# A change to a kernel

A Trainium2 kernel in raw Bass. Each change is traced through the code before it is run; then its result is given, and at the end why.

## The inputs

From the reference program:

~~~python
D_MODEL = 1024
BATCH = 1
SEQ = 256
DEPTH = 1
CTX_LEN = 256
GRID_W = 64
D_MIX = 1024
HEAD_DIM = 64
N_Q_HEADS = 8
N_KV_HEADS = 2
Q_PER_KV = N_Q_HEADS // N_KV_HEADS
D_ATTN = N_Q_HEADS * HEAD_DIM
D_KV = N_KV_HEADS * HEAD_DIM
N_GM_GROUPS = 8
GM_GROUP_DIM = 64
D_GM = N_GM_GROUPS * GM_GROUP_DIM
CHUNK = 128
Q_BLOCK = 128
D_IN = D_ATTN + 2 * D_KV + 2 * D_GM
ROPE_THETA = 10000.0
N_EXPERTS = 16
CAPACITY_FACTOR = 2
EXPERT_FF = 2048
EPS = 1e-6
DEPTH_2 = 2
QBLOCK = 128
WINDOW = 128
MLA_HEADS = D_MODEL // 128
MLA_Q_RANK = D_MODEL // 4
MLA_KV_RANK = D_MODEL // 8
MLA_NOPE = 64
MLA_ROPE = 32
MLA_V = 64
SWA_HEADS = D_MODEL // 128
SWA_KV_HEADS = SWA_HEADS // 4
SWA_HEAD_DIM = 64
FOX_HEADS = D_MODEL // 64
FOX_HEAD_DIM = 64
FOX_WIDTH = FOX_HEADS * FOX_HEAD_DIM
FORGET_BIAS_INIT = 2.0
EVEN_WIDTH = MLA_HEADS * MLA_V + SWA_HEADS * SWA_HEAD_DIM
ODD_SPLITS = (FOX_WIDTH, FOX_WIDTH, FOX_WIDTH, FOX_HEADS, FOX_WIDTH)
N_EVEN = (DEPTH_2 + 1) // 2
def setup_inputs(seed=0):
    out = dict(first_inputs(seed))
    for name, value in second_inputs(seed + 1).items():
        if name != "x":
            out[name + "_2"] = value
    return out
def setup_inputs(seed=0):
    import zlib
    import numpy as np
    out = dict(_drawn_inputs(seed))
    spreads = {}
    factors = {'q_gain': 8.0,
     'k_gain': 8.0,
     'v_gain': 3.978,
     'b_s': 4.162,
     'e_g_in_2': 3.283,
     'e_g_q_a_2': 8.0,
     'e_g_kv_a_2': 5.902,
     'e_sinks_2': 16.164,
     'o_g_in_2': 8.0,
     'o_b_f_2': 8.0}
    for name, (base, spread) in spreads.items():
        noise = np.random.default_rng([zlib.crc32(name.encode()), seed]).standard_normal(out[name].shape)
        drawn = base * np.exp(spread * noise) if base else spread * noise
        out[name] = __import__('jax').numpy.asarray(drawn.astype(out[name].dtype))
    for name, factor in factors.items():
        out[name] = (out[name] * factor).astype(out[name].dtype)
    return out
~~~

## The kernel

This version passes the check below. Parts that the changes do not touch are left out, as marked.

~~~python
from contextlib import ExitStack
import numpy as np
import concourse.bass as bass
from concourse import mybir
F32 = mybir.dt.float32
I32 = mybir.dt.int32
F32R = mybir.dt.float32r
ACT = mybir.ActivationFunctionType
ALU = mybir.AluOpType
AX = mybir.AxisListType
P = 128
D = 1024
T = 256
# ... lines 14 to 24 left out
S_RT, S_QG, S_KG, S_SINK, S_BF, S_WR, S_WF, S_END = np.cumsum([K_END, 107, 64, 64, 8, 16, 128, 128]).tolist()
# ... lines 26 to 54 left out
    def take(self, *args, **kw):
        return self
# ... lines 57 to 62 left out
    def mark(self, *names):
        self.n += 1
        for name in names:
            self.events[name] = (self.sem, self.n)
        return self.sem, 1
    def wait_ge(self, *names):
        for name in names:
            if name is None:
                continue
            sem, value = self.events.get(name, (None, 0)) if isinstance(self.e, Blank) else self.events[name]
            if self.passed.get(id(sem), 0) < value:
                self.passed[id(sem)] = value
                self.e.wait_ge(sem, value)
    def settle(self, instruction, *names):
        instruction.then_inc(*self.mark(*names))
        self.passed[id(self.sem)] = self.n
        self.e.wait_ge(self.sem, self.n)
class Banks:
    def __init__(self):
        self.of, self.was = {}, {}
        self.reset()
    def reset(self):
        self.turn, self.held, self.tenant = {}, set(), {}
    def take(self, key, group, hold=False):
        i = self.turn.get(group, 0)
        while group[i % len(group)] in self.held:
            i += 1
        self.turn[group] = i + 1
        b = group[i % len(group)]
        self.of[key] = b
        self.was[key] = ("out", self.tenant[b]) if b in self.tenant else None
        self.tenant[b] = key
        if hold:
            self.held.add(b)
        return b
# ... lines 98 to 102 left out
def body(ctx, nc, A, kin, out):
# ... lines 104 to 109 left out
    banks = Banks()
# ... lines 111 to 113 left out
    PS = ctx.enter_context(nc.psum_tensor("PS", [P, 8, 512], F32))
    def sb(name, *shape, dt=F32):
        return ctx.enter_context(nc.sbuf_tensor(name, [P, *shape], dt))
    KC = sb("KC", S_END)
    ident = KC[:, K_ID:K_ID + 128]
    tri = KC[:, K_TRI:K_TRI + 128]
    cmask = KC[:, K_CM:K_CM + 256]
# ... lines 121 to 127 left out
    X = sb("X", 2, D)
# ... lines 129 to 132 left out
    sinkb = KC[:, S_SINK:S_SINK + 8]
    bfb = KC[:, S_BF:S_BF + 16]
    bst = SG[:, 1, 0:512].rearrange("p (m i) -> p m i", m=4)
    XT = X[:].rearrange("p t (k q) -> p (t k) q", k=4)
    RT = KC[:, S_RT:S_RT + 107]
# ... lines 138 to 145 left out
    S = sb("S", SC)
# ... lines 147 to 149 left out
    def reg(off, *shape, of=S):
        n = int(np.prod(shape))
        assert off + n <= SC, (off, n)
        v = of[:, off:off + n]
        if len(shape) > 1:
            names = "abcd"[:len(shape)]
            v = v.rearrange("p (" + " ".join(names) + ") -> p " + " ".join(names),
                            **{k: s for k, s in zip(names, shape)})
        return v
    stn = [0]
    def col(n=1):
        stn[0] += n
        assert stn[0] <= 500
        return st[:, stn[0] - n:stn[0]]
# ... lines 164 to 169 left out
    ALL6 = (0, 1, 2, 3, 4, 5)
# ... lines 171 to 176 left out
    place, hilo, unit_sem, unit_of = {}, {}, {}, []
# ... lines 178 to 180 left out
    def unit(key, src, k, w, slot, hslot=None, off=0, hoff=0, share=None):
# ... lines 182 to 196 left out
        place[key] = view(ring[:, slot, :] if slot < NSLOT else reg(LENT[slot], SLOT), off, k, w)
# ... lines 198 to 233 left out
    for n, (key, w) in enumerate(later):
# ... lines 235 to 238 left out
    def used(key):
        return None if key is None else ("used", key)
# ... lines 241 to 244 left out
    c_gmix, c_gffn, c_ge, c_go = [RT[:, 8 * i:8 * i + 8] for i in (2, 3, 4, 5)]
    c_bmod, c_qa, c_kva, c_gf = RT[:, 48:96], RT[:, 96:98], RT[:, 98:99], RT[:, 99:107]
    XC = reg(6144, 2, D)
# ... lines 248 to 265 left out
    QN = reg(6144, 2, 512)
# ... lines 267 to 277 left out
    mx1, nm1, sm1 = col(16), col(16), col(16)
# ... lines 279 to 286 left out
    part = reg(13832, 256)
# ... lines 288 to 296 left out
    BIA = reg(14336, 8, 256)
# ... lines 298 to 325 left out
    HE = (regr(4096, 8, 256), extra(0, 8))
# ... lines 327 to 338 left out
    QK = reg(2048, 2, 8, 96)
    KM = reg(8192, 2, 8, 96)
    VM = reg(9728, 2, 8, 64)
    QMT = reg(10752, 8, 256)
# ... lines 343 to 350 stand in the diff
    KQR = regr(15488, 16)
    rs4 = col(2)
    HO = (regr(0, 8, 256), extra(0, 8))
    fl = col(32).rearrange("p (t h) -> p t h", t=2)
    F1, F2, F3, F4, F5 = [reg(14336 + 32 * i, 2, 16) for i in range(5)]
    QF = reg(2048, 8, 256)
# ... lines 357 to 363 stand in the diff
    def products(key, h, kk, wc, hc, swap=False):
        wh, wl = [w[:, kk, wc] for w in hilo[key]]
        hh, hl = h[0][:, kk, hc], h[1][:, kk, hc]
        return [(wh, hh), (wl, hh), (wh, hl)] if swap else [(hh, wh), (hh, wl), (hl, wh)]
    def out_of(i):
        return ("out", i)
    def hi_piece(act, key, c):
        hi, dst = hilo[key][0], place[key]
        step = max(1, hi.shape[1] // 4)
        act.wait_ge(("load", key))
        if hi_before[key] is not None and hi_before[key] != key:
            act.wait_ge(used(hi_before[key]))
        act.e.activation(hi[:, c:c + step, :], dst[:, c:c + step, :], ACT.Copy).then_inc(*act.mark(("hi", key, c)))
    def lo_piece(lane, key, c):
# ... lines 378 to 385 stand in the diff
    def hi_all(act, key):
        for c in pieces_of(key):
            hi_piece(act, key, c)
    def lo_all(lane, key):
        for c in pieces_of(key):
            lo_piece(lane, key, c)
    def transposes(pe, key, group, pieces, parts=P):
        b = banks.take(key, group)
        pe.wait_ge(banks.was[key])
        for i, in_ in enumerate(pieces):
            t = pe.e.transpose(PS[0:parts, b, 128 * i:128 * i + 128], in_, ident)
        t.then_inc(*pe.mark(key))
    def project(pe, key, ukey, h, tile, width, ks=range(8), o=0, final=False, first=()):
        b = banks.take(key, ALL6)
        pe.wait_ge(banks.was[key])
        for k in ks:
            pe.wait_ge(("split", ukey, k), first[k] if first else None)
            for n, (l_, r_) in enumerate(products(ukey, h, k, slice(o, o + width), slice(128 * tile, 128 * tile + 128))):
                m = pe.e.matmul(PS[:, b, 0:width], l_, r_, start=(k == ks[0] and n == 0), stop=(k == ks[-1] and n == 2))
        m.then_inc(*pe.mark(key, *([used(ukey)] if final else [])))
    def straight(pe, key, ukey, h, n2, final=False, ks=range(8), first=None):
        b = banks.take(key, ALL6)
        pe.wait_ge(banks.was[key])
        for nn in range(2):
            n = 2 * n2 + nn
            for k in ks:
                pe.wait_ge(("split", ukey, k), (first, k) if first else None)
                for m_, (l_, r_) in enumerate(products(ukey, h, k, slice(128 * n, 128 * n + 128), slice(0, 256), swap=True)):
                    m = pe.e.matmul(PS[:, b, 256 * nn:256 * nn + 256], l_, r_, start=(k == ks[0] and m_ == 0),
                                    stop=(k == ks[-1] and m_ == 2))
        m.then_inc(*pe.mark(key, *([used(ukey)] if final else [])))
    def copy_out(lane, key, dst, src, *names):
        if lane.name == "dve":
            lane.e.tensor_copy(dst, src).then_inc(*lane.mark(out_of(key), *names))
        else:
            lane.e.activation(dst, src, ACT.Copy).then_inc(*lane.mark(out_of(key), *names))
# ... lines 422 to 425 left out
    def rope(dve, name, dst1, dst2, x1, x2, c1, s2, s1, c2, tmp):
# ... lines 427 to 431 left out
        dve.e.tensor_tensor(dst1, dst1, tmp[0], ALU.subtract)
        dve.wait_ge((name, "d"))
# ... lines 434 to 443 stand in the diff
            nk = 128 * (i + 1)
            per = 512 // nk
            base = 8 * part if isinstance(part, int) else 0
            for h0 in range(base, base + 8, 2 * per):
                steps.append(dict(part=part, i=i, nk=nk, bank=m, first=h0 == base, last=h0 + 2 * per == base + 8,
                                  heads=[list(range(h0 + r, h0 + r + 2 * per, 2)) for r in range(2)]))
# ... lines 450 to 455 stand in the diff
        q = 2 * n + r - number
        return (a, "pv", q // 2, q % 2) if q >= 0 else None
    def columns(step, r, per_row):
        hs = step["heads"][r]
        return slice(per_row * step["i"] + hs[0], per_row * step["i"] + hs[-1] + 1, 2)
# ... lines 461 to 463 left out
    def values_flipped(pe, a, step, n, pt, number, value):
# ... lines 465 to 470 left out
        if step["first"]:
            pe.wait_ge(banks.was[o])
        nt = step["nk"] // 128
        for hh in range(len(step["heads"][0])):
            for s in range(nt):
                c = 128 * (nt * hh + s)
                for r in range(2):
                    h = step["heads"][r][hh]
                    m = pe.e.matmul(PS[64 * (h % 2):64 * (h % 2) + 64, b, 128 * (h % 8 // 2):128 * (h % 8 // 2) + 128],
                                    value(s, h), pt[(2 * n + r) % number][:, c:c + 128], start=s == 0, stop=s == nt - 1)
# ... lines 481 to 512 stand in the diff
        t.then_inc(*act.mark((a, "e", n, r)))
    def divide(dve, a, step, n, r, p, sm, cols, sinks=False):
        nk = step["nk"]
        dve.wait_ge((a, "e", n, r))
        if sinks:
            dve.settle(dve.e.tensor_tensor(sm[:, cols], sm[:, cols], esk[:, cols], ALU.add))
        dve.settle(dve.e.reciprocal(sm[:, cols], sm[:, cols]))
        for q in range(len(step["heads"][r])):
            c = slice(q * nk, q * nk + nk)
            i_ = cols.start + q * cols.step
            t = dve.e.tensor_scalar(p[:, c], p[:, c], sm[:, i_:i_ + 1], None, ALU.mult)
        t.then_inc(*dve.mark((a, "p", n, r)))
# ... lines 525 to 533 left out
        half = step["part"] if a == "o" else int(step["part"] == "swa")
# ... lines 535 to 537 left out
        hi, lo = [d[:, 4 * half:4 * half + 4, c] for d in dst]
# ... lines 539 to 550 left out
        for half in halves:
# ... lines 552 to 571 left out
    def gate_act(act, a, halves, splits):
        more = [(u, c) for u in splits for c in pieces_of(u)]
        for x, half in enumerate(halves):
            for y in range(8):
                n2, q = y // 4, y % 4
                if q == 3:
                    act.wait_ge(("gpre", a, half, n2))
                    d = SGT[:, 4 * half + 2 * n2:4 * half + 2 * n2 + 2, :]
                    v = PS[:, banks.of["gates", a, half, n2], :].rearrange("p (n t) -> p n t", n=2)
                    act.e.activation(v, d, ACT.Tanh, scale=0.5).then_inc(*act.mark(("tanh", a, half, n2)))
                if x == 1 and y < 4:
                    hi_piece(act, *more[y])
                yield
        for u, c in more[4:]:
            hi_piece(act, u, c)
            yield
    def gate_dve(dve, a, halves, late):
        for half in halves:
            for y in range(8):
                n2, q = y // 4, y % 4
                if q == 3:
                    dve.wait_ge(("gates", a, half, n2), ("rb", a))
                    v = PS[:, banks.of["gates", a, half, n2], :].rearrange("p (n t) -> p n t", n=2)
                    d = SGT[:, 4 * half + 2 * n2:4 * half + 2 * n2 + 2, :]
                    dve.e.tensor_tensor(d, v, bc(RB[:, 0, :], [P, 2, 256], 1), ALU.mult).then_inc(
                        *dve.mark(("gpre", a, half, n2)))
                    late.append((half, n2))
                yield
    def gate_finish(dve, a, late):
        while late:
            half, n2 = late.pop()
            key = ("gates", a, half, n2)
            dve.wait_ge(("tanh", a, half, n2))
            v = PS[:, banks.of[key], :].rearrange("p (n t) -> p n t", n=2)
            d = SGT[:, 4 * half + 2 * n2:4 * half + 2 * n2 + 2, :]
            dve.e.scalar_tensor_tensor(out=d, in0=v, scalar=1.0, in1=d, op0=ALU.add, op1=ALU.mult).then_inc(
                *dve.mark(("gate", a, half, n2), out_of(key)))
    def turn(side):
        next(side, None)
    def rest(side):
        for _ in side:
# ... lines 613 to 625 left out
        for key, src in unit_of:
# ... lines 627 to 629 left out
    def pe_program(pe):
# ... lines 631 to 686 left out
        for n2 in range(2):
# ... lines 688 to 750 left out
        side = beside()
# ... lines 752 to 799 left out
        for n2 in range(4):
# ... lines 801 to 925 left out
        for n2 in range(2):
# ... lines 927 to 940 left out
        pe.wait_ge(banks.was["vst"])
# ... lines 942 to 944 left out
        m.then_inc(*pe.mark("vst", used(("e", "kvs"))))
# ... lines 946 to 950 left out
        transposes(pe, "vs", ALL6, [VST[:, 128 * i:128 * i + 128] for i in range(2)])
        for i in range(2):
# ... lines 953 to 965 stand in the diff
                for r in range(2):
                    banks.take(("e", "s", n, r), ALL6)
                for r in range(2):
                    pe.wait_ge(banks.was["e", "s", n, r])
                if step["part"] == "swa":
                    pe.wait_ge(out_of(("qst", 0)), out_of(("qst", 1)), out_of("kst"))
                else:
                    pe.wait_ge(*[out_of((name, hp)) for name in ("QMT", "KMT") for hp in range(4)])
                for hh in range(len(step["heads"][0])):
                    for r in range(2):
                        h, b, c = step["heads"][r][hh], banks.of["e", "s", n, r], hh * nk
                        if step["part"] == "swa":
                            m = pe.e.matmul(PS[:, b, c:c + nk], QST[64 * r:64 * r + 64, h // 2, 128 * i:128 * i + 128],
                                            KST[64 * r:64 * r + 64, h // 4, 0:nk], start=True, stop=True)
                        else:
# ... lines 981 to 995 stand in the diff
                    values_flipped(pe, "e", A2[n - 1], n - 1, A2_PT, 2,
                                   lambda s, h: VS[:, s, 64 * (h // 4):64 * (h // 4) + 64])
                else:
                    pe.wait_ge(out_of(("kvup", 1, 1)))
# ... lines 1000 to 1010 stand in the diff
        pe.wait_ge(banks.was["ms4"], "sq4")
# ... lines 1012 to 1017 left out
        for n2 in range(2):
            straight(pe, ("q1", n2), ("o", "q1"), HO, n2, final=n2 == 1)
        for n2 in range(2):
# ... lines 1021 to 1025 left out
        pe.e.matmul(PS[:, b, 16:32], ones, F1[:, 0, :], start=False, stop=True).then_inc(*pe.mark("cumulated"))
        b = banks.take("flT", ALL6)
        pe.wait_ge(banks.was["flT"], out_of("cumulated"))
        for i in range(2):
            m = pe.e.transpose(PS[0:16, b, 128 * i:128 * i + 128], fl[:, i, :], ident)
        m.then_inc(*pe.mark("flT"))
        for n2 in range(2):
            straight(pe, ("k1", n2), ("o", "k1"), HO, n2, final=n2 == 1)
        for h in range(2):
            for i in range(2):
                project(pe, ("vf", h, i), ("o", f"v{h}"), HO, i, 512, final=i == 1)
# ... lines 1037 to 1046 stand in the diff
                for r in range(2):
                    banks.take(("o", "s", n, r), ALL6)
                for r in range(2):
                    pe.wait_ge(banks.was["o", "s", n, r])
                for hh in range(len(step["heads"][0])):
                    for r in range(2):
                        h, b, c, r0 = step["heads"][r][hh], banks.of["o", "s", n, r], hh * nk, 64 * r
                        pe.e.matmul(PS[:, b, c:c + nk], QF[r0:r0 + 64, h // 2, 128 * i:128 * i + 128],
                                    KF[r0:r0 + 64, h // 2, 0:nk], start=True, stop=False)
# ... lines 1056 to 1062 stand in the diff
                    pe.wait_ge(("o", "p", n - 1, r))
                    transposes(pe, ("o", "t", n - 1, r), ALL6,
# ... lines 1065 to 1079 stand in the diff
        for m_ in range(2):
            for q in range(4):
# ... lines 1082 to 1085 left out
        m.then_inc(*pe.mark((key, "part")))
        b2 = banks.take(key, ALL6)
        pe.wait_ge(banks.was[key], out_of((key, "part")))
# ... lines 1089 to 1091 left out
    def dve_program(dve):
# ... lines 1093 to 1259 left out
        side = beside()
        def maxima(n):
            i, hn = A1[n]
            for g in range(2):
# ... lines 1264 to 1267 left out
                dve.e.tensor_scalar(nm1[:, c], mx1[:, c], -0.125, None, ALU.mult).then_inc(*dve.mark((1, "nm", n, g)))
        maxima(0)
        for n in range(9):
            if n:
# ... lines 1272 to 1278 stand in the diff
                    idx = 8 * i + 4 * g + hn
                    c = slice(idx, idx + 1)
                    dve.wait_ge((1, "e", n, g))
# ... lines 1282 to 1287 stand in the diff
        rest(side)
        outputs_low(1)
        lo_piece(dve, ("out1", 1), 2)
        dve.stage("router")
        for n2 in range(1, 4):
            x1_add(n2, True)
        dve.wait_ge("shift")
        copy_out(dve, "shift", bbs, PS[:, banks.of["shift"], 0:16])
        for n2 in range(4):
# ... lines 1297 to 1362 left out
            dve.settle(dve.e.tensor_scalar(EQ[m], PS[:, banks.of["row", e_], 0:256], slotc, None, ALU.is_equal))
            if e_ >= 2:
                dve.wait_ge(("scatter", e_ - 2))
            dve.e.tensor_tensor(GT[m], PS[:, banks.of["row", e_], 256:512], EQ[m], ALU.mult).then_inc(
                *dve.mark(("gt", e_), out_of(("row", e_))))
# ... lines 1368 to 1418 left out
        for n2 in range(2):
# ... lines 1420 to 1442 left out
        for i in range(2):
            for o, w, h0, hn in ((0, 480, 0, 5), (480, 288, 5, 3)):
# ... lines 1445 to 1447 left out
                dve.wait_ge(("qk", i, o))
# ... lines 1449 to 1454 left out
        dve.e.tensor_tensor(QK[:, :, :, 80:96], QK[:, :, :, 80:96], qt2[1], ALU.add).then_inc(*dve.mark("qk"))
        for i in range(2):
            dve.wait_ge("kp")
# ... lines 1458 to 1463 stand in the diff
            turn(side)
        for dst, name in ((QMT, "QMT"), (KMT, "KMT")):
            for hp in (1, 3):
# ... lines 1467 to 1498 stand in the diff
        rest(side)
        gate_finish(dve, "e", late)
        gated(dve, None, "e", A2[-1], OT, ("product", "low"))
        def residual(name, i, h):
            c = slice(512 * h, 512 * h + 512)
            dve.wait_ge((name, h, i))
            dve.e.tensor_tensor(X[:, i, c], PS[:, banks.of[name, h, i], :], X[:, i, c], ALU.add).then_inc(
                *dve.mark(out_of((name, h, i))))
        def x3_add(n2, half):
            key = ("out2", n2, half)
            dve.wait_ge(key, "x2" if half else ("x3a", n2))
            v = XT[:, 2 * n2:2 * n2 + 2, :]
# ... lines 1511 to 1527 stand in the diff
        dve.e.tensor_scalar(rs4, PS[:, banks.of["ms4"], 0:2], EPS, None, ALU.add).then_inc(*dve.mark("ms4 eps", out_of("ms4")))
# ... lines 1529 to 1533 left out
        for n2 in range(2):
            straight_out("q0", n2, QF[:, 0:4, :], "o")
        dve.wait_ge(("forget", "part"))
# ... lines 1537 to 1557 left out
        for n2 in range(2):
            straight_out("q1", n2, QF[:, 4:8, :], "o")
        lo_all(dve, ("o", "k1"))
        for n2 in range(2):
# ... lines 1562 to 1566 left out
            dve.settle(dve.e.tensor_scalar(NC_[r:r + 16], PS[0:16, banks.of["flT"], 0:256], -8.0, None, ALU.mult))
            t = dve.e.scalar_tensor_tensor(out=NC_[r + 32:r + 48], in0=PS[0:16, banks.of["flT"], 0:256], scalar=-8.0,
                                           in1=NC_[0:16].bitcast(F32), op0=ALU.mult, op1=ALU.subtract)
        t.then_inc(*dve.mark(out_of("flT")))
        lo_all(dve, ("o", "v0"))
        for n2 in range(2):
            straight_out("k1", n2, KF[:, 4:8, :], "o")
        lo_all(dve, ("o", "v1"))
        for h in range(2):
# ... lines 1576 to 1578 left out
            lo_all(dve, ("o", f"g{h}"))
# ... lines 1580 to 1610 stand in the diff
        rest(side)
        gate_finish(dve, "o", late)
# ... lines 1613 to 1627 stand in the diff
    MAG = 12582912.0
    PI_ = 3.1415925
    def angles(dve):
# ... lines 1631 to 1637 left out
        for n, (quarter, shift) in enumerate(((0.25, float(np.pi / 2)), (0.0, 0.0))):
            r_ = rcs[:, n, :, :]
# ... lines 1640 to 1648 left out
    def act_program(act):
# ... lines 1650 to 1658 left out
        def mod_row(g, before=None):
# ... lines 1660 to 1687 left out
        for n2 in range(2):
# ... lines 1689 to 1724 left out
        side = beside()
# ... lines 1726 to 1748 left out
        for n2 in range(4):
            act.wait_ge(("x1", n2), ("sqa", 2) if n2 == 3 else None)
            dst = sqa if n2 == 0 else sq2[(n2 - 1) % 2]
            act.e.activation(dst.rearrange("p (k t) -> p k t", k=2), XT[:, 2 * n2:2 * n2 + 2, :], ACT.Square,
                             scale=float(D) ** -0.5).then_inc(*act.mark(("sq", n2)))
# ... lines 1754 to 1760 left out
        for i in range(2):
# ... lines 1762 to 1774 stand in the diff
            act.wait_ge(("xe", q, 0))
            for k in range(4):
                t = act.e.activation(expert_rows(k, e0, e1), PS[:, banks.of["xe", q, 0], w * k:w * k + w], ACT.Identity,
                                     bias=ab[:, 5, k:k + 1], scale=ab[:, 4, k:k + 1])
# ... lines 1779 to 1818 left out
        for kk in range(3):
            g_ = c_qa[:, kk:kk + 1] if kk < 2 else c_kva
            act.wait_ge(("ct", kk))
            act.e.activation(CT[0][:, kk, :], PS[:, banks.of["ct", kk], 0:256], ACT.Identity, bias=0.0,
                             scale=g_).then_inc(*act.mark(("ct hi", kk)))
        act.wait_ge("vst", ("rcs", 0), ("rcs", 1))
        copy_out(act, "vst", VST, PS[:, banks.of["vst"], 0:256], "vst rows")
        for i in range(2):
            for o, w, h0, hn in ((0, 480, 0, 5), (480, 288, 5, 3)):
                v = PS[:, banks.of["qup", i, o], 0:w].rearrange("p (h d) -> p h d", d=96)
                act.wait_ge(("qup", i, o))
                act.e.activation(QK[:, i, h0:h0 + hn, 0:64], v[:, :, 0:64], ACT.Copy).then_inc(*act.mark(("qk", i, o)))
# ... lines 1831 to 1836 left out
        for i in range(2):
            for o in range(2):
                v = PS[:, banks.of["kvup", i, o], :].rearrange("p (h d) -> p h d", d=128)
                act.wait_ge(("kvup", i, o))
                act.e.activation(KM[:, i, 4 * o:4 * o + 4, 0:64], v[:, :, 0:64], ACT.Copy)
# ... lines 1842 to 1847 stand in the diff
        for dst, name in ((QMT, "QMT"), (KMT, "KMT")):
            for hp in (0, 2):
# ... lines 1850 to 1862 stand in the diff
            exponents_even(n + 1)
# ... lines 1864 to 1872 left out
        act.e.activation(KQR, quarters, ACT.Copy).then_inc(*act.mark("kq"))
        for n2 in range(4):
# ... lines 1875 to 1885 left out
        act.e.activation(F2, F2, ACT.Exp).then_inc(*act.mark("f2 exp"))
# ... lines 1887 to 1891 left out
        for h in range(2):
            act.wait_ge(("vf", h, 0), "rs4")
            act.e.activation(VF[:, 0, 512 * h:512 * h + 512], PS[:, banks.of["vf", h, 0], :], ACT.Copy,
                             scale=rs4[:, 0:1]).then_inc(*act.mark(out_of(("vf", h, 0))))
            hi_all(act, ("o", f"g{h}"))
# ... lines 1897 to 1910 stand in the diff
            exponents_odd(n + 1)
# ... lines 1912 to 1917 left out
        for i in tile_squares(ssf, "out3", 8192, "ssf"):
            act.wait_ge(("result", i))
            act.e.dma_start(out.rearrange("(t p) d -> p t d", p=P)[:, i, :], Y4[:, i, :]).then_inc(sem_of("s_out"), 16)
# ... lines 1921 to 1983 left out
        tile_rstd(rsf, ssf, "rsf", "ssf")
# ... lines 1985 to 2036 left out
SMALL = ["c", "c_ctx", "g_mix", "g_ffn", "e_g_in_2", "o_g_in_2", "b_mod", "e_g_q_a_2", "e_g_kv_a_2", "g_final", "q_gain", "k_gain",
# ... lines 2038 to 2041 left out
    cols = [np.asarray(inputs[n]).reshape(-1, P).T for n in SMALL[:10]]
# ... lines 2043 to 2045 left out
    return np.concatenate(cols, axis=1)
# ... lines 2047 to 2074 left out
~~~

## The check

Each version is built for the chip and then run in the instruction-level simulator with its race detector on. The run must end, and the outputs must be finite and agree with the reference within bounds. A version can fail by a data race, a semaphore race, a deadlock, NaN or inf, wrong values, a read of memory that it has not written, or a refusal by the build. The simulator fills memory that was never written with NaN and refuses most reads of bytes that still belong to an earlier tile.

## Change 1, to the kernel above

~~~diff
--- before.py
+++ after.py
@@ -343,8 +343,8 @@
     KMT = reg(0, 8, 256)
     SGT = SG[:].rearrange("p t (a b) -> p (t a) b", a=4)
     OT = (regr(6144, 8, 256), extra(2048, 8))
-    mx2, nm2, sm2 = [col(16) for _ in range(3)]
-    mx3, nm3, sm3 = mx1, nm1, sm1
+    nm2, sm2 = [col(16) for _ in range(2)]
+    nm3, sm3 = nm1, sm1
     esk = col(16)
     NC_ = regr(14592, 256)
     WFZ = reg(14848, 8, 32)
@@ -357,7 +357,7 @@
     KF = reg(4096, 8, 256)
     VF = reg(6144, 2, D)
     OT3 = (regr(10752, 8, 256), extra(2048, 8))
-    mx4, nm4, sm4 = [reg(15360 + 32 * i, 32) for i in range(3)]
+    nm4, sm4 = [reg(15360 + 32 * i, 32) for i in range(2)]
     g2b = reg(4096, D)
     Y4 = reg(5120, 2, D)
     ssf, rsf = col(4), col(2)
@@ -378,8 +378,13 @@
         hi, lo = hilo[key]
         step = max(1, hi.shape[1] // 4)
         lane.wait_ge(("hi", key, c))
-        lane.e.tensor_tensor(lo[:, c:c + step, :], place[key][:, c:c + step, :], hi[:, c:c + step, :].bitcast(F32),
-                             ALU.subtract).then_inc(*lane.mark(*[("split", key, n) for n in range(c, c + step)]))
+        if lane.name == "pool":
+            parts = [(slice(n, n + 1), slice(o, o + 256)) for n in range(c, c + step) for o in range(0, hi.shape[2], 256)]
+        else:
+            parts = [(slice(c, c + step), slice(0, hi.shape[2]))]
+        for k, w in parts:
+            t = lane.e.tensor_tensor(lo[:, k, w], place[key][:, k, w], hi[:, k, w].bitcast(F32), ALU.subtract)
+        t.then_inc(*lane.mark(*[("split", key, n) for n in range(c, c + step)]))
     def pieces_of(key):
         k = hilo[key][0].shape[1]
         return range(0, k, max(1, k // 4))
@@ -434,10 +439,12 @@
         dve.e.tensor_tensor(dst2, dst2, tmp[1], ALU.add).then_inc(*dve.mark(name))
     A1 = [(i, n) for i in range(2) for n in range(4)]
     GROUPS = ((0, 1), (1, 4), (4, 8), (8, 12), (12, 16))
-    A2_PB = [reg(o, 512) for o in (2048, 2560, 3072, 9216)]
+    A2_PB = [reg(o, 512) for o in (6144, 6656, 3072, 9216, 2048, 2560)]
     A2_PT = [reg(8192, 512), reg(8704, 512)]
     A3_PB = [reg(8192 + 512 * n, 512) for n in range(4)]
     A3_PT = [reg(12800, 512), reg(13312, 512)]
+    def even_p(n, r):
+        return A2_PB[2 + (2 * n - 2 + r) % 4 if n else r]
     def steps_of(parts):
         steps = []
         for m, (part, i) in enumerate(parts):
@@ -450,6 +457,8 @@
         return steps
     A2 = steps_of((("swa", 0), ("swa", 1), ("mla", 1), ("mla", 0)))
     A3 = steps_of(((0, 0), (0, 1), (1, 1), (1, 0)))
+    OUT2 = ((1, 0), (1, 1), (0, 0), (0, 1), (1, 2), (0, 2), (1, 3), (0, 3))
+    OUT3 = ((1, 0), (0, 0), (1, 1), (0, 1))
     def p_free(a, n, r):
         return (a, "t", n - 2, r) if n >= 2 else None
     def pt_free(a, n, r, number):
@@ -481,32 +490,34 @@
                     if hh == len(step["heads"][0]) - 1 and s == nt - 1:
                         done = [o] if step["last"] and r == 1 else []
                         m.then_inc(*pe.mark((a, "pv", n, r), *done))
-    def largest(dve, a, step, n, r, p, mx, nm, cols, bias, scale, lower=None, shift=None):
+    def largest(dve, a, step, n, r, p, nm, cols, bias, scale, lower=None, shift=None):
         nk = step["nk"]
         b = banks.of[a, "s", n, r]
         dve.wait_ge((a, "s", n, r), p_free(a, n, r))
         for q, h in enumerate(step["heads"][r]):
             c = slice(q * nk, q * nk + nk)
             i_ = cols.start + q * cols.step
-            t = dve.e.tensor_tensor_reduce(p[:, c], PS[:, b, c], bias(h), scale, -3.0e38, ALU.add, ALU.max, mx[:, i_:i_ + 1])
-        dve.settle(t, out_of((a, "s", n, r)))
+            t = dve.e.tensor_tensor_reduce(p[:, c], PS[:, b, c], bias(h), -scale, 3.0e38, ALU.add, ALU.min, nm[:, i_:i_ + 1])
         if lower is not None:
-            dve.settle(dve.e.tensor_tensor(nm[:, cols], mx[:, cols], lower, ALU.max))
-            dve.settle(dve.e.tensor_scalar(nm[:, cols], nm[:, cols], -1.0, None, ALU.mult), (a, "nm", n, r))
+            dve.settle(t, out_of((a, "s", n, r)))
+            dve.settle(dve.e.scalar_tensor_tensor(out=nm[:, cols], in0=lower, scalar=-1.0, in1=nm[:, cols], op0=ALU.mult,
+                                                  op1=ALU.min), (a, "nm", n, r))
             dve.e.tensor_tensor(esk[:, cols], lower, nm[:, cols], ALU.add).then_inc(*dve.mark((a, "sink", n, r)))
         elif shift is not None:
-            dve.settle(dve.e.tensor_tensor(nm[:, cols], mx[:, cols], shift, ALU.add))
-            dve.e.scalar_tensor_tensor(out=nm[:, cols], in0=nm[:, cols], scalar=-1.0, in1=shift, op0=ALU.mult,
+            dve.settle(t, out_of((a, "s", n, r)))
+            dve.settle(dve.e.scalar_tensor_tensor(out=nm[:, cols], in0=nm[:, cols], scalar=1.0, in1=shift, op0=ALU.mult,
+                                                  op1=ALU.subtract))
+            dve.e.scalar_tensor_tensor(out=nm[:, cols], in0=nm[:, cols], scalar=1.0, in1=shift, op0=ALU.mult,
                                        op1=ALU.add).then_inc(*dve.mark((a, "nm", n, r)))
         else:
-            dve.e.tensor_scalar(nm[:, cols], mx[:, cols], -1.0, None, ALU.mult).then_inc(*dve.mark((a, "nm", n, r)))
+            t.then_inc(*dve.mark(out_of((a, "s", n, r)), (a, "nm", n, r)))
     def exponents(act, a, step, n, r, p, nm, sm, cols, sinks=False):
         nk = step["nk"]
         act.wait_ge((a, "nm", n, r))
         for q in range(len(step["heads"][r])):
             c = slice(q * nk, q * nk + nk)
             i_ = cols.start + q * cols.step
-            t = act.e.activation(p[:, c], p[:, c], ACT.Exp, bias=nm[:, i_:i_ + 1], accum_out=sm[:, i_:i_ + 1])
+            t = act.e.activation(p[:, c], p[:, c], ACT.Exp, bias=nm[:, i_:i_ + 1], scale=-1.0, accum_out=sm[:, i_:i_ + 1])
         if sinks:
             act.wait_ge((a, "sink", n, r))
             t = act.e.activation(esk[:, cols], esk[:, cols], ACT.Exp)
@@ -953,13 +964,6 @@
             for o in range(2):
                 project(pe, ("kvup", i, o), ("kvup",), (CT[0][:, 2:3, :], CT[1][:, 2:3, :]), i, 512, ks=range(1), o=512 * o,
                         final=i == 1 and o == 1)
-        side = gate_matmuls(pe, "e", (1, 0), HE)
-        for _ in range(4):
-            turn(side)
-        for src, name in ((QK, "QMT"), (KM, "KMT")):
-            pe.wait_ge("qk" if name == "QMT" else "km")
-            for hp in range(4):
-                transposes(pe, (name, hp), ALL6, [src[:, i, 2 * hp + hh, :] for hh in range(2) for i in range(2)], parts=96)
         def scores_even(n):
             if n < len(A2):
                 step, i, nk = A2[n], A2[n]["i"], A2[n]["nk"]
@@ -981,15 +985,28 @@
                             m = pe.e.matmul(PS[:, b, c:c + nk], QMT[0:96, h, 128 * i:128 * i + 128], KMT[0:96, h, 0:nk],
                                             start=True, stop=True)
                         score_mark(pe, m, "e", n, r, hh == len(step["heads"][0]) - 1)
+        def out2_part(half, n2):
+            pe.wait_ge(*[("e", "done", m_) for m_ in ((0, 1) if half else (2, 3))])
+            straight(pe, ("out2", n2, half), ("out2", n2 // 2), OT, n2 % 2, final=half == 0 and n2 % 2 == 1,
+                     ks=range(4 * half, 4 * half + 4))
         scores_even(0)
+        side = gate_matmuls(pe, "e", (1, 0), HE)
+        for _ in range(4):
+            turn(side)
+        for src, name in ((QK, "QMT"), (KM, "KMT")):
+            pe.wait_ge("qk" if name == "QMT" else "km")
+            for hp in range(4):
+                transposes(pe, (name, hp), ALL6, [src[:, i, 2 * hp + hh, :] for hh in range(2) for i in range(2)], parts=96)
         for n in range(len(A2) + 1):
             if n:
                 for r in range(2):
                     pe.wait_ge(("e", "p", n - 1, r))
                     transposes(pe, ("e", "t", n - 1, r), ALL6,
-                               [A2_PB[(2 * (n - 1) + r) % 4][:, 128 * s:128 * s + 128] for s in range(4)])
+                               [even_p(n - 1, r)[:, 128 * s:128 * s + 128] for s in range(4)])
             scores_even(n + 1)
             turn(side)
+            if n == len(A2):
+                out2_part(*OUT2[0])
             if n:
                 if A2[n - 1]["part"] == "swa":
                     pe.wait_ge(out_of("vs"))
@@ -1000,11 +1017,8 @@
                     values_flipped(pe, "e", A2[n - 1], n - 1, A2_PT, 2, lambda s, h: VM[:, s, h, :])
             turn(side)
         rest(side)
-        for half in (1, 0):
-            pe.wait_ge(*[("e", "done", m_) for m_ in ((0, 1) if half else (2, 3))])
-            for n2 in range(4):
-                straight(pe, ("out2", n2, half), ("out2", n2 // 2), OT, n2 % 2, final=half == 0 and n2 % 2 == 1,
-                         ks=range(4 * half, 4 * half + 4))
+        for half, n2 in OUT2[1:]:
+            out2_part(half, n2)
         pe.stage("odd")
         straight(pe, ("q0", 0), ("o", "q0"), HO, 0, first="ho")
         b = banks.take("ms4", ALL6)
@@ -1037,10 +1051,6 @@
         for i in range(2):
             for h in range(2):
                 transposes(pe, ("x3t", i, h), ALL6, [XT[:, 4 * h + k, 128 * i:128 * i + 128] for k in range(4)])
-        side = gate_matmuls(pe, "o", (0, 1), HO)
-        for _ in range(4):
-            turn(side)
-        pe.wait_ge(*[out_of((nm, n2)) for nm in ("q0", "q1", "k0", "k1") for n2 in range(2)], out_of("flT"), "kq")
         def scores_odd(n):
             if n < len(A3):
                 step, i, nk = A3[n], A3[n]["i"], A3[n]["nk"]
@@ -1056,7 +1066,22 @@
                         m = pe.e.matmul(PS[:, b, c:c + nk], KQR[r0:r0 + 48, h:h + 1].to_broadcast([48, 128]),
                                         NC_[r0:r0 + 48, 0:nk], start=False, stop=True)
                         score_mark(pe, m, "o", n, r, hh == len(step["heads"][0]) - 1)
+        def out3_part(i, h, ks):
+            key, ukey = ("out3", h, i), ("out3", h)
+            if ks[0] == 0:
+                banks.take(key, ALL6)
+                pe.wait_ge(banks.was[key])
+            for k in ks:
+                pe.wait_ge(("split", ukey, k), ("o", "done", (1 if i else 0) if k < 4 else (2 if i else 3)))
+                for n, (l_, r_) in enumerate(products(ukey, OT3, k, slice(0, 512), slice(128 * i, 128 * i + 128))):
+                    m = pe.e.matmul(PS[:, banks.of[key], :], l_, r_, start=(k == 0 and n == 0), stop=(k == 7 and n == 2))
+            if ks[-1] == 7:
+                m.then_inc(*pe.mark(key, *([used(ukey)] if i == 0 else [])))
+        pe.wait_ge(*[out_of((nm, n2)) for nm in ("q0", "q1", "k0", "k1") for n2 in range(2)], out_of("flT"), "kq")
         scores_odd(0)
+        side = gate_matmuls(pe, "o", (0, 1), HO)
+        for _ in range(4):
+            turn(side)
         for n in range(len(A3) + 1):
             if n:
                 for r in range(2):
@@ -1065,15 +1090,16 @@
                                [A3_PB[(2 * (n - 1) + r) % 4][:, 128 * s:128 * s + 128] for s in range(4)])
             scores_odd(n + 1)
             turn(side)
+            if n == len(A3):
+                out3_part(*OUT3[0], range(4))
             if n:
                 pe.wait_ge(*[out_of(("vf", h, i)) for h in range(2) for i in range(2)])
                 values_flipped(pe, "o", A3[n - 1], n - 1, A3_PT, 2, lambda s, h: VF[:, s, 64 * h:64 * h + 64])
             turn(side)
         rest(side)
-        for i in (1, 0):
-            for h in range(2):
-                project(pe, ("out3", h, i), ("out3", h), OT3, i, 512, final=i == 0,
-                        first=[("o", "done", 1 if i else 0)] * 4 + [("o", "done", 2 if i else 3)] * 4)
+        out3_part(*OUT3[0], range(4, 8))
+        for i, h in OUT3[1:]:
+            out3_part(i, h, range(8))
     def by_quarters(pe, key, lr, first):
         b = banks.take((key, "part"), ALL6)
         pe.wait_ge(banks.was[key, "part"], *first)
@@ -1272,7 +1298,6 @@
                 probabilities_out(dve, n - 1, 1)
             if n + 1 < 8:
                 maxima(n + 1)
-            turn(side)
             if n < 8:
                 i, hn = A1[n]
                 for g in range(2):
@@ -1282,6 +1307,7 @@
                     dve.settle(dve.e.reciprocal(sm1[:, c], sm1[:, c]))
                     p = PB[(2 * n + g) % 4]
                     dve.e.tensor_scalar(p, p, sm1[:, c], None, ALU.mult).then_inc(*dve.mark((1, "p", n, g)))
+            turn(side)
             turn(side)
             if n == 5:
                 outputs_low(0)
@@ -1458,6 +1484,25 @@
             t = dve.e.tensor_copy(KM[:, i, :, 64:96], bc(KP[:, i, :], [P, 8, 32], 1))
         dve.wait_ge(out_of(("kvup", 1, 1)))
         t.then_inc(*dve.mark("km"))
+        def largest_even(n):
+            if n < len(A2):
+                step, nk = A2[n], A2[n]["nk"]
+                for r in range(2):
+                    hs, p = step["heads"][r], even_p(n, r)
+                    if step["part"] == "mla":
+                        largest(dve, "e", step, n, r, p, nm2, columns(step, r, 8), lambda h: cmask[:, 256 - nk:256],
+                                96.0 ** -0.5)
+                    else:
+                        largest(dve, "e", step, n, r, p, nm3, columns(step, r, 8), lambda h: BIA[:, h, 256 - nk:256],
+                                0.125, lower=sinkb[:, hs[0]:hs[-1] + 1:2])
+        def divide_even(n):
+            if n < len(A2):
+                for r in range(2):
+                    divide(dve, "e", A2[n], n, r, even_p(n, r), sm2 if A2[n]["part"] == "mla" else sm3,
+                           columns(A2[n], r, 8), sinks=A2[n]["part"] == "swa")
+        dve.wait_ge("bias")
+        largest_even(0)
+        divide_even(0)
         late = []
         side = gate_dve(dve, "e", (1, 0), late)
         for _ in range(4):
@@ -1467,32 +1512,18 @@
                 dve.wait_ge((name, hp), "qk", out_of(("kvup", 1, 1)), "km")
                 copy_out(dve, (name, hp), dst[0:96, 2 * hp:2 * hp + 2, :],
                          PS[0:96, banks.of[name, hp], :].rearrange("p (h t) -> p h t", h=2))
-        dve.wait_ge(*[out_of((name, hp)) for name in ("QMT", "KMT") for hp in range(4)], "bias")
-        def largest_even(n):
-            if n < len(A2):
-                step, nk = A2[n], A2[n]["nk"]
-                for r in range(2):
-                    hs, p = step["heads"][r], A2_PB[(2 * n + r) % 4]
-                    if step["part"] == "mla":
-                        largest(dve, "e", step, n, r, p, mx2, nm2, columns(step, r, 8), lambda h: cmask[:, 256 - nk:256],
-                                96.0 ** -0.5)
-                    else:
-                        largest(dve, "e", step, n, r, p, mx3, nm3, columns(step, r, 8), lambda h: BIA[:, h, 256 - nk:256],
-                                0.125, lower=sinkb[:, hs[0]:hs[-1] + 1:2])
-        largest_even(0)
+        dve.wait_ge(*[out_of((name, hp)) for name in ("QMT", "KMT") for hp in range(4)])
         for n in range(len(A2) + 1):
-            gate_finish(dve, "e", late)
             if n:
                 turned_out(dve, "e", n - 1, 1, A2_PT, 2)
             largest_even(n + 1)
+            if n:
+                divide_even(n)
+            gate_finish(dve, "e", late)
             turn(side)
             ended = A2[n - 2] if n >= 2 and A2[n - 2]["last"] else None
             if ended:
                 gated(dve, None, "e", ended, OT, ("product",))
-            if n < len(A2):
-                for r in range(2):
-                    divide(dve, "e", A2[n], n, r, A2_PB[(2 * n + r) % 4], sm2 if A2[n]["part"] == "mla" else sm3,
-                           columns(A2[n], r, 8), sinks=A2[n]["part"] == "swa")
             turn(side)
             if ended:
                 gated(dve, None, "e", ended, OT, ("low",))
@@ -1511,17 +1542,17 @@
             dve.e.tensor_tensor(v, v, PS[:, banks.of[key], :].rearrange("p (n t) -> p n t", n=2), ALU.add).then_inc(
                 *dve.mark(("x3a" if half else "x3", n2), out_of(key)))
         lo_all(dve, ("out2", 1))
-        for n2 in range(4):
-            x3_add(n2, 1)
-        lo_all(dve, ("o", "q0"))
         dve.stage("odd")
-        for n2 in range(4):
-            x3_add(n2, 0)
-            for k in (2 * n2, 2 * n2 + 1):
-                dve.wait_ge(("ho hi", k), ("x3", n2))
-                dve.e.scalar_tensor_tensor(out=HO[1][:, k, :], in0=XT[:, k, :], scalar=c_go[:, k:k + 1],
-                                           in1=HO[0][:, k, :].bitcast(F32), op0=ALU.mult,
-                                           op1=ALU.subtract).then_inc(*dve.mark(("ho", k)))
+        for half, n2 in OUT2:
+            x3_add(n2, half)
+            if half == 0:
+                for k in (2 * n2, 2 * n2 + 1):
+                    dve.wait_ge(("ho hi", k), ("x3", n2))
+                    dve.e.scalar_tensor_tensor(out=HO[1][:, k, :], in0=XT[:, k, :], scalar=c_go[:, k:k + 1],
+                                               in1=HO[0][:, k, :].bitcast(F32), op0=ALU.mult,
+                                               op1=ALU.subtract).then_inc(*dve.mark(("ho", k)))
+                if n2 == 1:
+                    lo_all(dve, ("o", "q0"))
         dve.wait_ge(*[("sq3", n2) for n2 in range(4)])
         dve.e.tensor_reduce(sq4, sqs.rearrange("p c (r t) -> p t c r", r=2), AX.XY, ALU.add).then_inc(*dve.mark("sq4"))
         dve.wait_ge("ms4")
@@ -1580,31 +1611,35 @@
         dve.wait_ge(*[("x3t", i, h) for i in range(2) for h in range(2)])
         for i in range(2):
             copy_out(dve, ("x3t", i, 1), X[:, i, 512:1024], PS[:, banks.of["x3t", i, 1], :])
-        late = []
-        side = gate_dve(dve, "o", (0, 1), late)
-        for _ in range(4):
-            turn(side)
-        dve.wait_ge(out_of("cumulated"))
         def largest_odd(n):
             if n < len(A3):
                 step, nk = A3[n], A3[n]["nk"]
                 for r in range(2):
                     hs = step["heads"][r]
-                    largest(dve, "o", step, n, r, A3_PB[(2 * n + r) % 4], mx4, nm4, columns(step, r, 16),
+                    largest(dve, "o", step, n, r, A3_PB[(2 * n + r) % 4], nm4, columns(step, r, 16),
                             lambda h: cmask[:, 256 - nk:256], 0.125, shift=fl[:, step["i"], hs[0]:hs[-1] + 1:2])
+        def divide_odd(n):
+            if n < len(A3):
+                for r in range(2):
+                    divide(dve, "o", A3[n], n, r, A3_PB[(2 * n + r) % 4], sm4, columns(A3[n], r, 16))
+        dve.wait_ge(out_of("cumulated"))
         largest_odd(0)
+        divide_odd(0)
+        late = []
+        side = gate_dve(dve, "o", (0, 1), late)
+        for _ in range(4):
+            turn(side)
         for n in range(len(A3) + 1):
-            gate_finish(dve, "o", late)
             if n:
                 turned_out(dve, "o", n - 1, 1, A3_PT, 2)
             largest_odd(n + 1)
+            if n:
+                divide_odd(n)
+            gate_finish(dve, "o", late)
             turn(side)
             ended = A3[n - 2] if n >= 2 and A3[n - 2]["last"] else None
             if ended:
                 gated(dve, None, "o", ended, OT3, ("product",))
-            if n < len(A3):
-                for r in range(2):
-                    divide(dve, "o", A3[n], n, r, A3_PB[(2 * n + r) % 4], sm4, columns(A3[n], r, 16))
             turn(side)
             if ended:
                 gated(dve, None, "o", ended, OT3, ("low",))
@@ -1613,15 +1648,15 @@
         gated(dve, None, "o", A3[-1], OT3, ("product", "low"))
         lo_all(dve, ("out3", 1))
         dve.wait_ge(("load", "g_final_2"))
-        for i in (1, 0):
-            for h in range(2):
-                c = slice(512 * h, 512 * h + 512)
-                dve.wait_ge(out_of(("x3t", i, h)))
-                residual("out3", i, h)
-                dve.wait_ge(out_of(("out3", h, i)))
-                dve.e.tensor_tensor(Y4[:, i, c], X[:, i, c], g2b[:, c], ALU.mult).then_inc(*dve.mark(("y4", i, h)))
-            dve.wait_ge(("rsf", i), ("y4", i, 1))
-            dve.e.tensor_scalar(Y4[:, i, :], Y4[:, i, :], rsf[:, i:i + 1], None, ALU.mult).then_inc(*dve.mark(("result", i)))
+        for i, h in OUT3:
+            c = slice(512 * h, 512 * h + 512)
+            dve.wait_ge(out_of(("x3t", i, h)))
+            residual("out3", i, h)
+            dve.wait_ge(out_of(("out3", h, i)))
+            dve.e.tensor_tensor(Y4[:, i, c], X[:, i, c], g2b[:, c], ALU.mult).then_inc(*dve.mark(("y4", i, h)))
+            if h:
+                dve.wait_ge(("rsf", i), ("y4", i, 1))
+                dve.e.tensor_scalar(Y4[:, i, :], Y4[:, i, :], rsf[:, i:i + 1], None, ALU.mult).then_inc(*dve.mark(("result", i)))
     C1 = 6.28125
     C2 = float(np.float32(np.float32((2 * np.pi - C1) * 2 ** 20).round() / 2 ** 20))
     C3 = float(np.float32(2 * np.pi - C1 - C2))
@@ -1762,13 +1797,13 @@
             act.wait_ge(("x1t", i, 1))
             copy_out(act, ("x1t", i, 1), SG[:, i, 512:1024], PS[:, banks.of["x1t", i, 1], :])
         def tile_squares(ss_, name, off, mark):
-            for i in (1, 0):
-                for h in range(2):
-                    act.wait_ge(out_of((name, h, i)))
-                    act.settle(act.e.activation(reg(off, 512), X[:, i, 512 * h:512 * h + 512], ACT.Square,
-                                                scale=float(D) ** -0.5, accum_out=ss_[:, 2 * i + h:2 * i + h + 1]),
-                               *([(mark, i)] if h else []))
-                yield i
+            for i, h in OUT3:
+                act.wait_ge(out_of((name, h, i)))
+                act.settle(act.e.activation(reg(off, 512), X[:, i, 512 * h:512 * h + 512], ACT.Square,
+                                            scale=float(D) ** -0.5, accum_out=ss_[:, 2 * i + h:2 * i + h + 1]),
+                           *([(mark, i)] if h else []))
+                if h:
+                    yield i
         def gathered(q):
             e0, e1 = GROUPS[q]
             w = 32 * (e1 - e0)
@@ -1842,6 +1877,13 @@
                 act.e.activation(VM[:, i, 4 * o:4 * o + 4, :], v[:, :, 64:128], ACT.Copy).then_inc(
                     *act.mark(out_of(("kvup", i, o))))
         hi_all(act, ("e", "g0"))
+        def exponents_even(n):
+            if n < len(A2):
+                swa = A2[n]["part"] == "swa"
+                for r in range(2):
+                    exponents(act, "e", A2[n], n, r, even_p(n, r), nm3 if swa else nm2, sm3 if swa else sm2,
+                              columns(A2[n], r, 8), sinks=swa)
+        exponents_even(0)
         side = gate_act(act, "e", (1, 0), (("out2", 0), ("out2", 1)))
         for _ in range(4):
             turn(side)
@@ -1850,13 +1892,6 @@
                 act.wait_ge((name, hp), "qk", out_of(("kvup", 1, 1)), "km")
                 copy_out(act, (name, hp), dst[0:96, 2 * hp:2 * hp + 2, :],
                          PS[0:96, banks.of[name, hp], :].rearrange("p (h t) -> p h t", h=2))
-        def exponents_even(n):
-            if n < len(A2):
-                swa = A2[n]["part"] == "swa"
-                for r in range(2):
-                    exponents(act, "e", A2[n], n, r, A2_PB[(2 * n + r) % 4], nm3 if swa else nm2, sm3 if swa else sm2,
-                              columns(A2[n], r, 8), sinks=swa)
-        exponents_even(0)
         for n in range(len(A2) + 1):
             if n:
                 turned_out(act, "e", n - 1, 0, A2_PT, 2)
@@ -1897,14 +1932,14 @@
         act.wait_ge(*[("x3t", i, h) for i in range(2) for h in range(2)])
         for i in range(2):
             copy_out(act, ("x3t", i, 0), X[:, i, 0:512], PS[:, banks.of["x3t", i, 0], :])
-        side = gate_act(act, "o", (0, 1), (("out3", 0), ("out3", 1)))
-        for _ in range(4):
-            turn(side)
         def exponents_odd(n):
             if n < len(A3):
                 for r in range(2):
                     exponents(act, "o", A3[n], n, r, A3_PB[(2 * n + r) % 4], nm4, sm4, columns(A3[n], r, 16))
         exponents_odd(0)
+        side = gate_act(act, "o", (0, 1), (("out3", 0), ("out3", 1)))
+        for _ in range(4):
+            turn(side)
         for n in range(len(A3) + 1):
             if n:
                 turned_out(act, "o", n - 1, 0, A3_PT, 2)
~~~

### Trace

1. Diff in order.
 - Removes `mx2/mx3/mx4`; `nm4, sm4` become regs 15360 and 15392.
 - `lo_piece` on the pool lane is cut into [P,1,256] subtractions.
 - `A2_PB` gets six regs with `even_p`; `OUT2` and `OUT3` set output order.
 - `largest` reduces a negated score by min; `exponents` takes `scale=-1.0`.
 - PE even: `scores_even(0)` moves before the gates and the QMT/KMT transposes; `out2_part` runs once inside the loop.
 - PE odd: the same, with `out3_part` split in two.
 - DVE: layer-one `turn(side)` moves behind the divide; first maxima and divide come before the gates; `gate_finish` moves down; x3 and final orders change.
 - ACT: `tile_squares` follows `OUT3`; `exponents(0)` comes before the gates.

2. Removed names. The printed users of mx2, mx3 and mx4 are all edited. `nm4` occupies 15360–15391 and `sm4` 15392–15423, below KQR at 15488. `st` columns shrink.

3. Pool pieces: is the single increment enough? For k-step 2 and width 512 there are four subtractions, with only the last marked. Cores take instructions in turn, each on its own partitions, and the last one completes when all eight cores finish; the Trainium skill's warning concerns a Pool instruction reading partitions another core wrote, and each piece here reads only its own slice of `place` and `hi`, which no other piece in this loop writes. Widths visible through `straight` and `project` (512, 1024) divide by 256. Other unit widths are left out. Operands stay in SBUF.

4. Sign algebra. The constant arguments are `-scale, 3.0e38, ALU.add, ALU.min`, where `scale, -3.0e38, add, max` stood. NC_ is built with a factor -8 and scores use 0.125, so the scale multiplies the score. Does it multiply the mask as well? If scale applied before the add, p would be -s·scale + mask and the mask would keep its sign, which would be wrong. With (in0 add in1)·scale, p = -(s+bias)·scale and the min is -max. The operand order (scale beside the initial value, op0 joining the two tensors) fits the second reading; the printed lines do not settle it further. Then exp(-p + nm) = exp(scaled - max).

5. `lower`: (lower·-1) min nm = -max(lower, max); then `esk` = lower + nm, as before. `t` is settled first, so nm is visible; the stt is settled before esk reads it. `shift`: nm - shift, settled, then + shift; this equals the old shift - (mx + shift) with identical roundings. Plain branch: the last reduce carries both marks, and ACT reads every head's nm after it. VectorE is a strict FIFO per the Trainium skill, so earlier heads are finished. One PSUM input and one SBUF input: legal.

6. `even_p`. n=0: 6144, 6656. n=1: 2+(0+r)%4 gives 3072, 9216. n=2: 2048, 2560. n=3: 3072, 9216 again; n=5 likewise. `p_free` waits for t(n-2): n=3 waits t(1) and n=4 waits t(2), the previous tenants. Correct.

7. Are those bytes free? QK is 2048–3583 and KM 8192–9727, both still being transposed during step 0; step 0's p uses neither. Step 1 writes 3072 and 9216 only after `dve.wait_ge(*[out_of((name, hp)) ...])`, whose copies follow the transposes. OT hi is 6144–8191: swa is half 1, 7168–8191; mla is half 0, 6144–7167. Steps are 0 swa0, 1–2 swa1, 3–4 mla1, 5 mla0, so half 0 is first written when A2[4] has ended, at n=6, long after t(0) read 6144. Earlier holders there, such as QN and XC, belong to work before kvup; DVE has waited `out_of(("kvup", 1, 1))`, the last projection. Lines 327–338, holding other buffers, are left out.

8. Moved waits, even. `scores_even(0)` keeps its qst/kst waits; those outs sit before `km` in the lanes, since everything printed after it does not produce them. "bias" is now waited before the first maxima, its first BIA read. Cycle test: PE s(0) → DVE nm(0) → ACT e(0) → DVE divide → gate on DVE (`gpre`) → ACT tanh. PE needs no gate result before its scores. ACT issues `hi_all g0` before `exponents_even(0)`, so the gates' splits do not wait on the attention. No cycle.

9. Bank rotation. After kvup take four banks, s0 takes two and the gates one, then the transposes; QMT and KMT may wait for s0's out, given by `largest_even(0)` ahead of every QMT copy. Closed.

10. `gate_finish` lower in the loop. Late entries arise before the loop, then at the second turn of n=1, 3, 5; they finish at n=0, 2, 4, 6, still above `gated`. `gated` for A2[0] at n=2 finds both half-1 gates; A2[4] at n=6 finds half 0. PE takes gates (0,0) after `scores_even(3)`, and `largest_even(1)` or (3) precedes the finish it may need, fed by scores already issued. No cycle.

11. `divide_even(n)` follows `largest_even(n+1)`. The latter waits t(n-1), which needs p(n-1), divided one iteration earlier. For n=1, p(0) is divided before the loop. Last: divide(5) at n=5, t(5) at n=6.

12. `out2_part(1,0)` at n=6: done 0 and 1 come from `gated` at n=2 and n=4. Hi of ("out2",0) comes in ACT's turns y=0..3 of the second half, n=2 and 3. Its lo is not on the printed DVE lines; it belongs to an unprinted lane. All sixteen PE gate turns end at n=5, so any slot they hold is marked used.

13. `OUT2`: ("out2",0) is used by (1,0),(1,1),(0,0),(0,1), final at (0,1); ("out2",1) ends at (0,3). Both `used` marks are last. DVE adds in the same order; each n2 has half 1 before half 0. Does `lo_all q0` after n2=1 stall? Suppose its hi waits used of out2 1: PE's seventh and eighth takes reuse banks of (1,0),(1,1), already out. PE ends; no cycle.

14. Odd. Waits for q, k, flT and kq remain before `scores_odd(0)`; `cumulated` before `largest_odd(0)`. p(0) is at 8192–9215, not HO (0–2047), which the gates read. Same lane order as the even case.

15. `out3_part`: (1,0) opens with k=0 start and closes at k=7. Between its halves PE writes pv, outside that bank; ALL6 is not turned six times, so its bank stays its own. Done indices 1/2 for i=1 and 0/3 for i=0 equal the old list. Final marks at i=0 are last for each h.

16. Final order (1,0),(0,0),(1,1),(0,1): ACT yields 1 after (1,1), and DVE waits `rsf 1` after its residual of (1,1), already done. ACT's `result 1` wait precedes squares of (0,1), which DVE reaches after result 1. No cycle. A second user of `tile_squares`, if any, is not printed.

17. Layer-one `turn(side)` moves behind the divide. The side's content is left out; the divide waits ACT `e`, fed by `nm` from `maxima`, which precedes both.

18. No fault follows from the printed lines. The riskiest access is step 0's p at 6144–7167, closed by the kvup out wait before it and by half 0 of OT starting at n=6. Unprinted buffers and side work leave some doubt. The version should pass.

Verdict before the run: it passes the check (chance of passing: 75 in 100).

### Result

The version passed the check. It also gave the right result on a Trainium2 chip.

## Why change 1 passed

A near version failed with a data race:

~~~text
RaceCondition: Single-core race (core 0)
WRITE(S) without proper synchronization with prior op WRITE(S) which is Activation instruction #223, but this WRITE is only synchronized with Activation instructions through #222.
Prior Instruction I-7429 : ACT Activation wait:S[s_dve_even]>=69 out=[dt.float32@S_set+3072:[[16384, 128], [1, 256]], dt.float32@st_set+100:[[500, 128], [1, 1]]] in=[dt.float32@S_set+3072:[[16384, 128], [1, 256]], dt.float32@st_set+84:[[500, 128], [1, 1]], -1, 0] func=ActivationFunctionType.Exp 
[cut]
~~~

From that version to this one:

~~~diff
--- before.py
+++ after.py
@@ -445,5 +445,5 @@
     A3_PT = [reg(12800, 512), reg(13312, 512)]
     def even_p(n, r):
-        return A2_PB[2 * n + r if n < 2 else 2 + (2 * n + r) % 4]
+        return A2_PB[2 + (2 * n - 2 + r) % 4 if n else r]
     def steps_of(parts):
         steps = []
~~~

The likeliest break is reuse of the probability buffers. Before the loop DVE runs `largest_even(0)` and `divide_even(0)`; inside it, `largest_even(n + 1)` is issued ahead of `divide_even(n)`. When the scores of step n+1 are written, DVE has therefore not yet waited for step n's exponentials. Protection reaches back only as far as `p_free` does, to the transposes of two steps earlier, so a buffer may return no sooner than two steps later.

`A2_PB[2 + (2 * n - 2 + r) % 4 if n else r]` gives step 0 6144 and 6656, step 1 3072 and 9216, step 2 2048 and 2560, step 3 3072 and 9216 again. Step 3 waits ("e","t",1,r), which follows step 1's divide and its exponentials.

The near version's `2 + (2 * n + r) % 4` gave step 2 indices 2 and 3, the same as step 1. Step 2 waits only for t(0). The message names the ACT Exp on `S_set+3072`, 256 wide, as the prior write, ordered only through #222. The later write is not named; likely it is `largest` for step 2, r=0. The deciding rule, reuse distance against `p_free`, comes from the code; the message confirms it.

The trace in hindsight. Step 6 decided it: it lists the buffers of steps 0 to 3 and 5 and matches the reuses at steps 3 and 4 to `p_free`, and step 11 adds the order of divide and maxima. The pass settles step 4's open question of how the scale meets the mask, and the doubts about buffers in left-out lines. Steps 3, 7, 12 and 17 lean partly on left-out lines (other unit widths, earlier holders of 6144, the lane of the low pieces, the side's content). Step 18 named 6144–7167 as riskiest, while the near version broke at 3072.

To carry over. When a software pipeline moves the next step's write ahead of the current step's wait, list the buffer of every step and check that each reuse is at least as many steps away as the release wait looks back, especially where a special first step shifts the rotation.
